# A change to a kernel

A Trainium2 kernel in raw Bass. Each change is traced through the code before it is run; then its result is given, and at the end why.

## The inputs

From the reference program:

~~~python
D_MODEL = 1024
BATCH = 1
SEQ = 2048
DEPTH = 1
F32 = jnp.float32
EPS = 1e-6
N_MEM = 256
D_MIX = D_MODEL
D_A = D_MIX // 4
D_B = D_MIX // 4
D_C = D_MIX // 4
D_D = D_MIX - D_A - D_B - D_C
HG_HEADS = 4
HG_DK = D_A // HG_HEADS
HG_DV = D_A // HG_HEADS
HG_CHUNK = 64
LRU_BLOCKS = 4
LRU_BW = D_B // LRU_BLOCKS
LRU_CONV = 4
LRU_C = 8.0
S5_GROUP = 16
S5_GROUPS = D_C // S5_GROUP
S5_STATE = 64
RW_HEADS = 4
RW_HD = D_D // RW_HEADS
RW_DECAY_LORA = 32
RW_A_LORA = 32
RW_G_LORA = 64
RW_LN_EPS = 64e-5
P_D = 3 * D_D + RW_DECAY_LORA + RW_A_LORA + RW_G_LORA
XA_HEADS = 4
XA_HD = D_MODEL // XA_HEADS
D_FF = 2816
FFN_CONV = 3
IN_SIZES = (D_A, D_A, D_A, D_A, D_B, D_B, D_C, P_D)
P_IN = sum(IN_SIZES)
IN_SPLITS = tuple(int(v) for v in np.cumsum(IN_SIZES)[:-1])
RW_SPLITS = tuple(int(v) for v in np.cumsum((D_D, D_D, D_D, RW_DECAY_LORA, RW_A_LORA, RW_G_LORA))[:-1])
kernel_name = 'hymba_style_hgrn2_rglru_s5_rwkv7_hybrid'
~~~

The reference program's inputs, by name, type and shape:

~~~text
x: float32 [1, 2048, 1024]
mem: float32 [1, 256, 1024]
lb_param: float32 [1, 256]
mix_norm: float32 [1, 1024]
w_in: float32 [1, 1024, 2688]
w_out: float32 [1, 1024, 1024]
hg_norm: float32 [1, 256]
lru_conv_w: float32 [1, 4, 256]
lru_conv_b: float32 [1, 256]
lru_wa: float32 [1, 4, 64, 64]
lru_ba: float32 [1, 4, 64]
lru_wx: float32 [1, 4, 64, 64]
lru_bx: float32 [1, 4, 64]
lru_lam: float32 [1, 4, 64]
lru_norm: float32 [1, 256]
s5_a_re: float32 [1, 16, 64]
s5_a_im: float32 [1, 16, 64]
s5_log_dt: float32 [1, 16]
s5_b_re: float32 [1, 16, 64, 16]
s5_b_im: float32 [1, 16, 64, 16]
s5_c_re: float32 [1, 16, 16, 64]
s5_c_im: float32 [1, 16, 16, 64]
s5_d: float32 [1, 256]
s5_w_glu: float32 [1, 256, 256]
s5_b_glu: float32 [1, 256]
s5_norm: float32 [1, 256]
rw_mu: float32 [1, 896]
rw_w0: float32 [1, 256]
rw_w_up: float32 [1, 32, 256]
rw_a0: float32 [1, 256]
rw_a_up: float32 [1, 32, 256]
rw_g_up: float32 [1, 64, 256]
rw_k_k: float32 [1, 256]
rw_k_a: float32 [1, 256]
rw_r_k: float32 [1, 4, 64]
rw_ln_g: float32 [1, 256]
rw_ln_b: float32 [1, 256]
xa_norm: float32 [1, 1024]
xa_mem_norm: float32 [1, 1024]
xa_wq: float32 [1, 1024, 1024]
xa_wkv: float32 [1, 1024, 2048]
xa_wo: float32 [1, 1024, 1024]
ffn_norm: float32 [1, 1024]
ffn_w_up: float32 [1, 1024, 5632]
ffn_conv_w: float32 [1, 3, 5632]
ffn_conv_b: float32 [1, 5632]
ffn_w_down: float32 [1, 2816, 1024]
final_norm: float32 [1024]
~~~

## The kernel

This version passes the check below. Parts that the changes do not touch are left out, as marked.

~~~python
from contextlib import ExitStack
import concourse.bass as bass
import numpy as np
from concourse import mybir
F32 = mybir.dt.float32
F32R = mybir.dt.float32r
I32 = mybir.dt.int32
ALU = mybir.AluOpType
ACT = mybir.ActivationFunctionType
AX_X = mybir.AxisListType.X
P = 128
SEQ, D_MODEL, N_MEM = 2048, 1024, 256
KT = D_MODEL // P
G2 = 2
TB = 512
NB = SEQ // TB
TC = 128
# ... lines 18 to 23 left out
HD = 64
# ... lines 25 to 34 left out
SCAN = ("q", "k", "cum", "r", "kp", "kk", "b", "csig")
LATE = ("ag", "dg", "bonus", "yb", "yc")
class Signal:
    def __init__(self, sem, n=1, unit=1, seed=0):
        self.sem, self.n, self.unit, self.seed = sem, n, unit, seed
    def at(self, p, k=None, back=0):
        k = self.n if k is None else k + 1
        return self.sem, p * (self.n * self.unit) + ((self.seed - back) * self.n + k) * self.unit
# ... lines 43 to 45 left out
    def __init__(self, engine, sem, p=0, n=0):
        self.engine, self.sem, self.p, self.n, self.k = engine, sem, p, n, 0
    def done(self, instruction, signal=None, k=0):
        if signal is None:
            instruction.then_inc(self.sem, 1)
            self.k += 1
            self.engine.wait_ge(self.sem, self.p * self.n + self.k)
        else:
            instruction.then_inc(signal.sem, 1)
            self.engine.wait_ge(*signal.at(self.p, k))
    def check(self):
        assert self.k == self.n, f"{self.k} instructions of its own in a pass, {self.n} were said"
def load_constants(nc, ctx, mixers, D):
    def sb(name, shape, dt=F32):
        return ctx.enter_context(nc.sbuf_tensor(name, shape, dt))
# ... lines 61 to 69 left out
    C = {"prm": prm, "ident": cst[:, 0:P], "headones": cst[:, P:2 * P], "ones": cst[:, 2 * P:3 * P], "reset": cst[:, 3 * P:],
         "pair_mask": masks[:, 0:2 * P].rearrange("p (m n) -> p m n", m=2),
         "level_mask": masks[:, 2 * P:].rearrange("p (m n) -> p m n", n=HD),
         "lora": lora, "lru_w": lru_w, "loaded": sem("constants_loaded"), "loaded_n": 5 * 16,
# ... lines 74 to 85 left out
    with nc.Block() as block:
        @block.sync
        def _(sp):
            for dst, src in ((prm[:], D["prm"]), (cst[:], D["cst"]), (masks[:], D["masks"]), (lora[:], D["lora"]),
                             (lru_w[:], D["lru_w"])):
                sp.dma_start(dst, src).then_inc(C["loaded"], 16)
        @block.scalar
        def _(act):
            own = Own(act, own_a)
            act.wait_ge(C["loaded"], C["loaded_n"])
            own.done(act.activation(d[5], cols("lru_lam", G2), ACT.Abs))
            own.done(act.activation(d[5], d[5], ACT.Exp, scale=-1.0))
            own.done(act.activation(d[5], d[5], ACT.Ln, bias=1.0))
        @block.vector
        def _(dve):
            own = Own(dve, own_v)
            dve.wait_ge(C["loaded"], C["loaded_n"])
# ... lines 103 to 114 left out
def project_and_prepare(nc, ctx, D, C):
    with ExitStack() as mem:
        def sb(name, shape, dt=F32):
            return mem.enter_context(nc.sbuf_tensor(name, shape, dt))
# ... lines 119 to 135 left out
        T["cum"], T["h"] = T["e"], T["gi"]
# ... lines 137 to 145 left out
        col, ident, headones, ones = C["col"], C["ident"], C["headones"], C["ones"]
# ... lines 147 to 236 left out
        def _(pe):
            for s in (proj_done, vaux_done):
                s.seed_by(pe)
            pe.wait_ge(C["loaded"], C["loaded_n"])
            def turn_block(p):
                pe.wait_ge(*xn_ready.at(p))
                for k in range(KT):
                    if k >= 2:
                        pe.wait_ge(*hn_ready.at(p, k - 2))
                    for j in range(CB):
                        mm = pe.transpose(turn[:, k % 2, j * P:(j + 1) * P], x_t[:, j, k * P:(k + 1) * P], ident)
                    mm.then_inc(turned.sem, 1)
            def run(p, has_next):
# ... lines 250 to 254 left out
                def small_products(n):
# ... lines 256 to 273 left out
                    if n in (16, 17):
                        t = n - 16
                        dve_bank_free(4 + t)
                        for j in range(CB):
                            mm = pe.transpose(aux_v[:, j * P:(j + 1) * P], z[:, 5 + t, 1 + j * P:1 + (j + 1) * P], ident)
                        mm.then_inc(vaux_done.sem, 1)
                def with_tokens_across(m):
                    pe.wait_ge(*proj_out.at(p, TOK + m))
                    pe.wait_ge(*aux_out.at(p, 10 + m - 2))
                    for j in range(CB):
                        mm = pe.transpose(aux_a[:, m % 2, j * P:(j + 1) * P], late_tile(m)[:, j * P:(j + 1) * P], ident)
# ... lines 285 to 310 left out
        def _(act):
# ... lines 312 to 328 left out
            def run(p, has_next):
# ... lines 330 to 379 left out
                own.done(act.activation(T["e"][:], T["e"][:], ACT.Exp, scale=-1.0))
                act.wait_ge(*f_clamped.at(p))
                own.done(act.activation(T["ag"][:], T["ag"][:], ACT.Exp, scale=-1.0))
                for t in range(G2):
                    act.wait_ge(*csig_done.at(p, t))
                    act.activation(T["decay"][:, t], T["gr"][:, t], ACT.Exp, scale=C["log_a"][:, t:t + 1]).then_inc(a_ready.sem, 1)
# ... lines 386 to 421 left out
        def _(dve):
# ... lines 423 to 446 left out
            def run(p, has_next):
# ... lines 448 to 505 left out
                for t in range(G2):
                    own.done(dve.tensor_tensor_scan(T["cum"][:, t], chunk_start, T["e"][:, t], 0.0, ALU.mult, ALU.add))
# ... lines 508 to 532 left out
                dve.wait_ge(*b_root.at(p))
                own.done(dve.reciprocal(T["inv"][:, 0], T["inv"][:, 0]))
                for t in range(G2):
                    own.done(dve.scalar_tensor_tensor(T["h"][:, t], T["h"][:, t], col("lru_norm", t), T["inv"][:, 0],
                                                      ALU.mult, ALU.mult), *((dve_end,) if t else ()))
                own.check()
            mean_square(0)
            scale_block(0)
            gained(0)
            blocks(nc.vector.Fori, run)
def scan_chunks(nc, ctx, D, C):
    with ExitStack() as mem:
        def sb(name, shape, dt=F32):
            return mem.enter_context(nc.sbuf_tensor(name, shape, dt))
        def bank(name, shape):
            return mem.enter_context(nc.psum_tensor(name, shape, F32))
        def sig(name, n=1, unit=1, seed=0):
            return Signal(nc.alloc_semaphore(name), n, unit, seed)
        H = G2 * 2
        NL = len(LEVELS)
        NI = NL - 2
        MID = TC // 2 - 1
        feats = [sb(f"feats{u}", [P, len(SCAN) - 1, G2, TC]) for u in range(2)]
        cs = [sb(f"cs{u}", [P, G2, 1 + TC]) for u in range(2)]
        va = [sb(f"va{u}", [P, G2 * P]) for u in range(2)]
        vd = [sb(f"vd{u}", [P, G2 * P]) for u in range(2)]
        halves = [sb(f"halves{u}", [P, NL, G2, TC]) for u in range(2)]
        e_from = [sb(f"e_from{u}", [P, G2, 1 + TC]) for u in range(2)]
        e_to = [sb(f"e_to{u}", [P, G2, TC]) for u in range(2)]
        kr = [sb(f"kr{u}", [P, G2, 2, TC]) for u in range(2)]
        bk = [sb(f"bk{u}", [P, 2, G2, TC]) for u in range(2)]
        qc = [sb(f"qc{u}", [P, G2, TC]) for u in range(2)]
        kc = [sb(f"kc{u}", [P, G2, TC]) for u in range(2)]
        small = [sb(f"small{u}", [P, 6, G2]) for u in range(2)]
        grow = sb("grow", [P, G2])
        scores_d = [sb(f"scores_d{u}", [P, 3, H, TC]) for u in range(2)]
        diag_a = sb("diag_a", [P, H, HD])
        scores_a = [sb(f"scores_a{u}", [P, H, TC]) for u in range(2)]
        low = sb("low", [P, H, HD])
        corner_d = [sb(f"corner_d{u}", [P, H, HD]) for u in range(2)]
        first = sb("first_off", [P, H, HD])
        off = sb("off", [P, NI, H, HD])
        inv_start = sb("inv_start", [P, H, HD])
        invs = sb("invs", [P, 2, H, HD])
        w = sb("w", [P, H, HD])
        corner_y = sb("corner_y", [P, H, HD])
        inv = [sb(f"inv{u}", [P, H, TC]) for u in range(2)]
        bk_tok = [sb(f"bk_tok{u}", [P, 2, G2, TC]) for u in range(2)]
        kc_tok = [sb(f"kc_tok{u}", [P, G2, TC]) for u in range(2)]
        rhs = sb("rhs", [P, H, HD])
        sa = sb("sa", [P, H, HD])
        state_a = [sb(f"state_a{u}", [P, G2, HD]) for u in range(2)]
        state_d = [sb(f"state_d{u}", [P, G2, HD]) for u in range(2)]
        grown_a = sb("grown_a", [P, G2, HD])
        grown_d = sb("grown_d", [P, G2, HD])
        oy = [sb(f"oy{u}", [P, 2, G2, TC]) for u in range(2)]
        ps_t = bank("ps_t", [P, 2, TB])
        ps_k = bank("ps_k", [P, 2, TB])
        ps_g = bank("ps_g", [P, 2, TB])
        ps_q = bank("ps_q", [P, 2, TB])
        ident, level_mask, pair_mask = C["ident"], C["level_mask"], C["pair_mask"]
        eye = level_mask[:, NI + 1:NI + 2]
        Q, K, CUM, R, KP, KK, B = range(len(SCAN) - 1)
        BR, KPK, KPR = range(3)
        loaded = [sig(f"loaded{u}", 2, 16) for u in range(2)]
        v_loaded = [sig(f"v_loaded{u}", 2, 16) for u in range(2)]
        mids, exp_d, kr_ready = (sig(n) for n in ("mids", "exp_d", "kr_ready"))
        exponents, exp_a, halves_ready = sig("exponents", 2), sig("exp_a", 2), sig("halves_ready")
        exp_qk, qk_ready = sig("exp_qk"), sig("qk_ready")
        t_done, low_out, corner_out = sig("t_done"), sig("low_out"), sig("corner_out")
        first_inv, off_ready = sig("first_inv"), sig("off_ready", NI)
        kinds_done, kinds_out = sig("kinds_done", 2), sig("kinds_out", 3)
# ... lines 605 to 608 left out
        turned_k, tok_out = sig("turned_k"), sig("tok_out", 1, 1, 1)
        pairs_a, scored_a, raw_used = sig("pairs_a", 2), sig("scored_a", 2), sig("raw_used")
        diag_out = sig("diag_out", 1, 1, 1)
# ... lines 612 to 624 left out
        def heads(mask, n):
            return mask.broadcast_to([P, H, n])
# ... lines 627 to 631 left out
        def _(sp):
            for s in stored:
                s.seed_by(sp)
            def load(p, u):
                at = bass.ds(p, 1)
                for dst, src in ((feats[u][:], D["scan"][at, :, 0:len(SCAN) - 1]), (cs[u][:, :, 1:], D["scan"][at, :, len(SCAN) - 1])):
                    names = " ".join("bcd"[:len(src.shape) - 2])
                    sp.dma_start(dst, src.rearrange(f"a p {names} -> (a p) {names}")).then_inc(loaded[u].sem, 16)
# ... lines 640 to 643 left out
            def run(i, k, u, steps, has_b):
# ... lines 645 to 650 left out
                if has_b:
# ... lines 652 to 659 left out
        def _(pool):
# ... lines 661 to 664 left out
            def prepare(p, k, u):
                pool.wait_ge(*loaded[u].at(k))
                q, kk, cum = feats[u][:, Q], feats[u][:, K], feats[u][:, CUM]
                for part in PARTS:
                    for m in part:
                        b = LEVELS[m]
                        (c0, c1), (x0, x1) = sides(cum, b), sides(halves[u][:, m], b)
                        middle = c0[:, :, :, b - 1:b].broadcast_to([P, G2, TC // (2 * b), b])
                        pool.tensor_tensor(x0, middle, c0, ALU.subtract)
                        last = pool.tensor_tensor(x1, c1, middle, ALU.subtract)
                    last.then_inc(exponents.sem, 1)
                for n, part in enumerate(PARTS):
                    pool.wait_ge(*exp_a.at(p, n))
                    for m in part:
                        b = LEVELS[m]
                        (k0, _), (_, q1), (x0, x1) = sides(kk, b), sides(q, b), sides(halves[u][:, m], b)
                        pool.tensor_tensor(x0, x0, k0, ALU.mult)
                        last = pool.tensor_tensor(x1, x1, q1, ALU.mult)
                last.then_inc(halves_ready.sem, 1)
            def run(i, k, u, steps, has_b):
                if steps > 0:
                    n = i + 1
                    pool.wait_ge(*low_out.at(n))
                    pool.wait_ge(*inv_out.at(n - 1)) if has_b else None
                    for m in range(NI):
                        pool.tensor_tensor(off[:, m], low[:], heads(level_mask[:, m + 1:m + 2], HD), ALU.mult).then_inc(off_ready.sem, 1)
                if steps > 1:
                    if has_b:
                        pool.wait_ge(*scored_a.at(i, 1))
                    prepare(i + 2, k + 1, u)
            pool.wait_ge(C["loaded"], C["loaded_n"])
            prepare(0, 0, 0)
            iterations(run)
        @block.scalar
        def _(act):
            act.wait_ge(C["prepared"], 1)
            for s in (cx_out, tok_out, oy_out, diag_out):
                s.seed_by(act)
            def prepare_d(p, u):
                act.wait_ge(*mids.at(p))
                s = small[u]
                for t in range(G2):
                    act.activation(e_from[u][:, t], cs[u][:, t], ACT.Exp, bias=s[:, 0, t:t + 1], scale=DECAY)
                    act.activation(e_to[u][:, t], cs[u][:, t, 1:], ACT.Exp, bias=s[:, 1, t:t + 1], scale=-DECAY)
                act.activation(s[:, 3], s[:, 1], ACT.Exp)
                act.activation(s[:, 4], s[:, 2], ACT.Exp, scale=DECAY).then_inc(exp_d.sem, 1)
            def prepare_a(p, u):
                cum = feats[u][:, CUM]
                act.activation(qc[u][:], cum, ACT.Exp)
                for t in range(G2):
                    act.activation(kc[u][:, t], cum[:, t], ACT.Exp, bias=cum[:, t, TC - 1:TC], scale=-1.0)
                act.activation(small[u][:, 5], cum[:, :, TC - 1], ACT.Exp).then_inc(exp_qk.sem, 1)
            def exp_halves(p, u, n):
                act.wait_ge(*exponents.at(p, n))
                at = slice(0, 3) if n == 0 else slice(3, NL)
                act.activation(halves[u][:, at], halves[u][:, at], ACT.Exp).then_inc(exp_a.sem, 1)
            def triangles_out(n, v):
                act.wait_ge(*t_done.at(n))
                act.activation(low[:].rearrange("p (q t) n -> p q (t n)", q=2), ps_t[:, :, 0:G2 * HD], ACT.Copy).then_inc(low_out.sem, 1)
                act.activation(corner_d[v][0:HD].rearrange("p (q t) n -> p q (t n)", q=2), ps_t[0:HD, :, G2 * HD:2 * G2 * HD],
                               ACT.Copy).then_inc(corner_out.sem, 1)
            def run(i, k, u, steps, has_b):
                n, v = i + 1, 1 - u
                has_a, has_prep = steps > 0, steps > 1
                if has_a:
                    act.wait_ge(*x0_done.at(n))
                    act.activation(invs[:].rearrange("p a h n -> p a (h n)"), ps_g[:, :, 2 * P:], ACT.Copy).then_inc(x0_out.sem, 1)
                if has_b:
                    act.wait_ge(*rhs_done.at(i))
                    act.activation(rhs[:].rearrange("p (q t) n -> p q (t n)", q=2), ps_t[:, :, 2 * G2 * HD:3 * G2 * HD], ACT.Copy,
                                   scale=-1.0).then_inc(rhs_ready.sem, 1)
                if has_b:
                    act.wait_ge(*sa_done.at(i))
                    act.activation(sa[:].rearrange("p h n -> p (h n)"), ps_t[:, 1, 0:H * HD], ACT.Copy).then_inc(sa_ready.sem, 1)
                for level in range(NI - 1):
                    if has_a:
                        act.wait_ge(*x_done.at(n, level))
                        act.activation(invs[:].rearrange("p a h n -> p a (h n)"), ps_g[:, :, 2 * P:], ACT.Copy).then_inc(x_out.sem, 1)
                    if level == 0 and has_b:
                        act.wait_ge(*scored_a.at(i, 1))
                        for j in range(2):
                            last = act.activation(scores_a[u][rows(j), :, rows(j)], diag_a[rows(j)], ACT.Copy)
# ... lines 747 to 759 stand in the diff
                if has_a:
                    act.wait_ge(*x_done.at(n, NI - 1))
                    act.activation(invs[0:HD, 0].rearrange("p h n -> p (h n)"), ps_g[0:HD, 0, 2 * P:], ACT.Copy)
                    for j in range(2):
                        last = act.activation(inv[v][rows(j), :, rows(j)], ps_g[rows(j), 1, 2 * P:].rearrange("p (h n) -> p h n", n=HD), ACT.Copy)
                    last.then_inc(inv_out.sem, 1)
                    if has_prep:
                        triangles_out(n + 1, u)
                    act.wait_ge(*turned_k.at(n))
                    act.activation(bk_tok[v][:].rearrange("p a t n -> p (a t n)"), ps_k[:, 0], ACT.Copy)
                    act.activation(kc_tok[v][:].rearrange("p t n -> p (t n)"), ps_k[:, 1, 0:G2 * TC], ACT.Copy).then_inc(tok_out.sem, 1)
                    act.wait_ge(*cx_done.at(n))
                    act.activation(inv[v][0:HD, :, HD:], ps_g[0:HD, 1, 0:2 * P].rearrange("p (h n) -> p h n", n=HD), ACT.Copy, scale=-1.0).then_inc(cx_out.sem, 1)
            act.wait_ge(*loaded[0].at(0))
            prepare_d(0, 0)
            exp_halves(0, 0, 0)
            exp_halves(0, 0, 1)
            prepare_a(0, 0)
            triangles_out(0, 0)
            iterations(run)
        @block.vector
        def _(dve):
            start = Own(dve, own["start"])
            dve.wait_ge(C["prepared"], 1)
            zeros = [x[u][:] for u in range(2) for x in (state_a, state_d, scores_a, scores_d, inv)]
            for x in (*zeros, diag_a[:], cs[0][:, :, 0:1], cs[1][:, :, 0:1]):
                last = dve.memset(x, 0.0)
            start.done(last)
            dve.wait_ge(C["loaded"], C["loaded_n"])
            states.seed_by(dve)
            def hold(sem, value):
                dve.wait_ge(sem, value)
            def prepare_mid(p, k, u):
                dve.wait_ge(*loaded[u].at(k))
                mid, s = cs[u][:, :, 1 + MID], small[u]
                dve.tensor_scalar(s[:, 0], mid, -DECAY, None, ALU.mult)
                dve.tensor_scalar(s[:, 1], mid, DECAY, None, ALU.mult)
                dve.tensor_tensor(s[:, 2], cs[u][:, :, TC], mid, ALU.subtract).then_inc(mids.sem, 1)
            def prepare_kr(p, u):
                f = feats[u]
                dve.wait_ge(*exp_d.at(p))
                dve.tensor_tensor(kr[u][:, :, 0], f[:, KK], e_from[u][:, :, 0:TC], ALU.mult)
                dve.tensor_tensor(kr[u][:, :, 1], f[:, R], e_from[u][:, :, 1:], ALU.mult)
                dve.tensor_tensor(bk[u][:, 0], f[:, B], e_to[u][:], ALU.mult)
                dve.tensor_tensor(bk[u][:, 1], f[:, KP], e_to[u][:], ALU.mult).then_inc(kr_ready.sem, 1)
            def prepare_qk(p, u):
                f = feats[u]
                dve.wait_ge(*exp_qk.at(p))
                dve.tensor_tensor(qc[u][:], qc[u][:], f[:, Q], ALU.mult)
                dve.tensor_tensor(kc[u][:], kc[u][:], f[:, K], ALU.mult).then_inc(qk_ready.sem, 1)
            def state_steps(i, u):
                me = Own(dve, own["dve_b"], i, 2)
                dve.tensor_tensor(grow[:], small[u][:, 4], small[1 - u][:, 3], ALU.mult)
                me.done(dve.tensor_tensor(grown_a[:], state_a[u][:], small[u][:, 5].rearrange("p (t n) -> p t n", n=1).broadcast_to([P, G2, HD]),
                                          ALU.mult))
                dve.wait_ge(*ds_done.at(i))
                b = ps_t[:, 1]
                me.done(dve.tensor_tensor(grown_d[:], b[:, 2 * P:3 * P].rearrange("p (t n) -> p t n", t=G2), state_d[u][:], ALU.add))
                dve.tensor_tensor(state_a[1 - u][:], b[:, 3 * P:].rearrange("p (t n) -> p t n", t=G2), grown_a[:], ALU.add)
                dve.tensor_tensor(state_d[1 - u][:], grown_d[:], grow[:].rearrange("p (t n) -> p t n", n=1).broadcast_to([P, G2, HD]),
                                  ALU.mult).then_inc(states.sem, 1)
                me.check()
            def kind(v, c, at):
                m = 0 if c == KPK else 1
                mask = pair_mask[:, m:m + 1].bitcast(I32).rearrange("p a (b n) -> p a b n", b=1).broadcast_to([P, 2, G2, TC])
                dve.copy_predicated(scores_d[v][:, c].rearrange("p (q t) n -> p q t n", q=2), mask,
                                    ps_k[:, :, at:at + G2 * TC].rearrange("p q (t n) -> p q t n", t=G2)).then_inc(kinds_out.sem, 1)
            def pick(me, m, at):
                mask = level_mask[:, m:m + 1].bitcast(I32).rearrange("p a (b n) -> p a b n", b=1).broadcast_to([P, 2, G2, HD])
                return dve.copy_predicated(diag_a[:].rearrange("p (q t) n -> p q t n", q=2), mask,
                                           ps_q[:, :, at * P:(at + 1) * P].rearrange("p q (t n) -> p q t n", t=G2))
            def wait_own(me, last):
                last.then_inc(me.sem, 1)
                me.k += 1
                hold(me.sem, me.p * me.n + me.k)
            def start_inverse(n):
                dve.wait_ge(*low_out.at(n))
                me.done(dve.tensor_tensor(first[:], low[:], heads(level_mask[:, 0:1], HD), ALU.mult))
                dve.tensor_tensor(inv_start[:], heads(eye, HD), first[:], ALU.subtract).then_inc(first_inv.sem, 1)
            me = Own(dve, own["dve_a"])
            def run(i, k, u, steps, has_b):
                n, v = i + 1, 1 - u
                has_a, has_prep = steps > 0, steps > 1
                def multiply(level):
                    dve.wait_ge(*y_done.at(n, level))
                    dve.tensor_tensor(w[:], heads(eye, HD), ps_g[:, 0, 0:2 * P].rearrange("p (h n) -> p h n", n=HD),
                                      ALU.subtract).then_inc(w_ready.sem, 1)
                if has_a:
                    hold(*out_done.at(n, back=2))
                    hold(*kinds_done.at(n, 0))
                    kind(v, KPK, 0)
                    kind(v, BR, G2 * TC)
                    multiply(0)
# ... lines 853 to 858 stand in the diff
                    wait_own(me, pick(me, NI + 1, 0))
                    wait_own(me, pick(me, 0, 1))
                    wait_own(me, pick(me, 1, 2))
                    pick(me, 2, 3).then_inc(scored_a.sem, 1)
                if has_b and has_a:
# ... lines 864 to 871 stand in the diff
                    if has_b:
                        dve.wait_ge(*out_done.at(i))
                    prepare_kr(i + 2, u)
                if has_a:
                    multiply(4)
                    dve.wait_ge(*cy_done.at(n))
                    dve.tensor_copy(corner_y[HD:].rearrange("p h n -> p (h n)"), ps_g[HD:, 0, 0:2 * P]).then_inc(cy_out.sem, 1)
                if has_prep:
                    start_inverse(n + 1)
                if has_a:
                    dve.wait_ge(*pairs_a.at(n, 1))
                    dve.tensor_copy(scores_a[v][0:HD, :, HD:].rearrange("p (q t) n -> p q t n", q=2),
                                    ps_q[0:HD, :, 3 * P:].rearrange("p q (t n) -> p q t n", t=G2))
                    hold(*scored_a.at(n, 0))
                    wait_own(me, pick(me, 3, 0))
                    wait_own(me, pick(me, 4, 1))
                    pick(me, 5, 2).then_inc(scored_a.sem, 1)
            prepare_mid(0, 0, 0)
            prepare_kr(0, 0)
            start_inverse(0)
            iterations(run)
        @block.tensor
        def _(pe):
            pe.wait_ge(C["loaded"], C["loaded_n"])
            out_done.seed_by(pe)
            def hold(at):
                pe.wait_ge(*at)
            def blocks():
                return ((j, rows(j)) for j in range(2))
            def new(transposed, half, h):
                return ps_g[rows(half), transposed, 2 * P + h * HD:2 * P + (h + 1) * HD]
            def triangles(n, v):
# ... lines 904 to 906 left out
                for t in range(G2):
                    for q, j in ((0, 0), (1, 1), (0, 1), (1, 0)):
                        pe.matmul(ps_t[rows(j), q, t * HD:(t + 1) * HD], bk[v][rows(q), 0, t, rows(j)], kr[v][rows(q), t, 0, rows(j)],
                                  start=True, stop=True)
                for t in range(G2):
                    for q in range(2):
                        mm = pe.matmul(ps_t[0:HD, q, (G2 + t) * HD:(G2 + t + 1) * HD], bk[v][rows(q), 0, t, 0:HD],
                                       kr[v][rows(q), t, 0, HD:], start=True, stop=True)
                mm.then_inc(t_done.sem, 1)
            def kind(v, c, at):
                for t in range(G2):
                    for q in range(2):
                        mm = pe.matmul(ps_k[:, q, at + t * TC:at + (t + 1) * TC], bk[v][rows(q), 0 if c == BR else 1, t],
                                       kr[v][rows(q), t, 0 if c == KPK else 1], start=True, stop=True)
                return mm
            def first_inverse(n):
                hold(first_inv.at(n))
                hold(cx_out.at(n, back=1))
                for h in range(H):
                    for j, r in blocks():
                        pe.matmul(new(0, j, h), inv_start[r, h], ident[r, r], start=True, stop=True)
                    for j, r in blocks():
                        mm = pe.matmul(new(1, 1 - j, h), ident[r, r], inv_start[r, h], start=True, stop=True)
                mm.then_inc(x0_done.sem, 1)
            def off_times(n, level):
                hold(off_ready.at(n, level))
                hold(x_out.at(n, level - 1) if level else x0_out.at(n))
                for h in range(H):
                    for j, r in blocks():
                        mm = pe.matmul(ps_g[rows(1 - j), 0, h * HD:(h + 1) * HD], off[r, level, h], invs[r, 0, h], start=True, stop=True)
                mm.then_inc(y_done.sem, 1)
            def new_inverse(n, level):
                hold(w_ready.at(n, level))
                last = level == NI - 1
                for h in range(H):
                    for j, r in blocks():
                        if not last or j == 1:
                            pe.matmul(new(0, 1 - j, h), invs[r, 1, h], w[r, h], start=True, stop=True)
                    for j, r in blocks():
                        mm = pe.matmul(new(1, 1 - j if last else j, h), w[r, h], invs[r, 1, h], start=True, stop=True)
                mm.then_inc(x_done.sem, 1)
# ... lines 948 to 957 left out
            def pairs(v, m, at):
                f, x = feats[v], halves[v]
                for t in range(G2):
                    if m == 0:
                        for q in range(2):
                            mm = pe.matmul(ps_q[0:HD, q, at * P + t * HD:at * P + (t + 1) * HD], x[rows(q), m, t, 0:HD], x[rows(q), m, t, HD:],
                                           start=True, stop=True)
                        continue
                    for q, j in ((0, 0), (1, 1), (0, 1), (1, 0)):
                        lhs, rhs_ = (f[rows(q), K, t], f[rows(q), Q, t]) if m is None else (x[rows(q), m, t],) * 2
                        mm = pe.matmul(ps_q[rows(j), q, at * P + t * HD:at * P + (t + 1) * HD], lhs[:, rows(j)], rhs_[:, rows(j)],
                                       start=True, stop=True)
                return mm
            def right_sides(i, k, u):
                hold(states.at(i, back=1))
                hold(v_loaded[u].at(k))
                hold(kinds_out.at(i))
                def to(q, t):
                    return ps_t[:, q, 2 * P + t * HD:2 * P + (t + 1) * HD]
                for t in range(G2):
                    for q in range(2):
                        pe.matmul(to(q, t), scores_d[u][:, KPK, slot(q, t)], vd[u][:, head(q, t)], start=t == 0, stop=False,
                                  skip_group_check=True)
                for t in range(G2):
                    for q in range(2):
                        mm = pe.matmul(to(q, t), kr[u][rows(q), t, 0], state_d[u][rows(q), t], start=False, stop=True, skip_group_check=True)
                mm.then_inc(rhs_done.sem, 1)
            def solved(i, u):
                hold(rhs_ready.at(i))
                hold(cx_out.at(i))
                for h in range(H):
                    mm = pe.matmul(ps_t[:, 1, h * HD:(h + 1) * HD], inv[u][:, h], rhs[:, h], start=True, stop=True)
                mm.then_inc(sa_done.sem, 1)
            def grown(i, u):
                hold(sa_ready.at(i))
                hold(tok_out.at(i))
                for t in range(G2):
                    for q in range(2):
                        pe.matmul(ps_t[rows(q), 1, 3 * P + t * HD:3 * P + (t + 1) * HD], kc_tok[u][:, t, rows(q)], va[u][:, head(q, t)],
                                  start=True, stop=True)
                for t in range(G2):
                    for q in range(2):
                        to = ps_t[rows(q), 1, 2 * P + t * HD:2 * P + (t + 1) * HD]
# ... lines 1001 to 1014 stand in the diff
                        mm = pe.matmul(ps_t[rows(q), 0, (part * G2 + t) * TC:(part * G2 + t + 1) * TC],
# ... lines 1016 to 1021 stand in the diff
                kind(v, BR, G2 * TC).then_inc(kinds_done.sem, 1)
            def run(i, k, u, steps, has_b):
                n, v = i + 1, 1 - u
                has_a, has_prep = steps > 0, steps > 1
                if has_a:
                    hold(corner_out.at(n))
                    first_inverse(n)
                if has_b:
                    if not has_a:
                        hold(oy_out.at(i, back=1))
                    right_sides(i, k, u)
                if has_a:
                    off_times(n, 0)
                if has_b:
                    solved(i, u)
                if has_a:
                    new_inverse(n, 0)
                    hold(kinds_out.at(n, 1))
                    kind(v, KPR, 0).then_inc(kinds_done.sem, 1)
                    off_times(n, 1)
                    hold(halves_ready.at(n))
                    hold(scored_a.at(n - 1, 1)) if has_b else None
                    hold(qk_ready.at(n))
                    pairs(v, None, 0).then_inc(raw_used.sem, 1)
                    pairs(v, 6, 1)
                    new_inverse(n, 1)
                    pairs(v, 5, 2)
                    pairs(v, 4, 3).then_inc(pairs_a.sem, 1)
                if has_b:
                    grown(i, u)
# ... lines 1052 to 1078 stand in the diff
                if has_prep:
                    first_kinds(n + 1, u)
            triangles(0, 0)
            first_kinds(0, 0)
            iterations(run)
def state_space(nc, ctx, D, C):
    with ExitStack() as mem:
        def sb(name, shape, dt=F32):
            return mem.enter_context(nc.sbuf_tensor(name, shape, dt))
        def sig(name, n=1, unit=1, seed=0):
            return Signal(nc.alloc_semaphore(name), n, unit, seed)
        NG, NP, GC = 16, 64, 16
        L = P // GC
        NS = SEQ // L
        HALF = NS // 2
        STEPS = NS.bit_length() - 1
        NBANK = 8
        raw = sb("s5_raw", [P, 3, NG])
        b_in, c_in = sb("b_in", [P, 2, NG, GC]), sb("c_in", [P, 2, NG, GC])
        d_skip = sb("d_skip", [P, NG])
        sign = sb("sign", [P, 2])
        corner = sb("corner", [P, P])
        w_glu = sb("w_glu", [P, G2, G2, P])
        v = [sb(f"s5_v{n}", [P, NG]) for n in range(8)]
        re, im = sb("pow_re", [P, L + 1, NG]), sb("pow_im", [P, L + 1, NG])
        sre, sim = sb("sgn_re", [P, L + 1, NG]), sb("sgn_im", [P, L + 1, NG])
        simb = sb("sgn_imb", [P, L + 1, NG])
        mr, mi = sb("step_re", [P, 2, NG]), sb("step_im", [P, 2, NG])
        coef = sb("coef", [P, 2, NG, 2])
        b_bar = sb("b_bar", [P, 2, NG, GC])
# ... lines 1109 to 1124 left out
        ident, ones, col = C["ident"], C["ones"], C["col"]
        loaded, u_in = sig("s5_loaded", 7, 16), sig("u_in", 1, 16)
# ... lines 1127 to 1143 left out
        def _(sp):
            for dst, src in ((raw, "s5_raw"), (b_in, "s5_b"), (c_in, "s5_c"), (d_skip, "s5_d"), (sign, "s5_sign"),
                             (corner, "s5_corner"), (w_glu, "s5_glu")):
                sp.dma_start(dst[:], D[src]).then_inc(loaded.sem, 16)
# ... lines 1148 to 1156 left out
        def _(act):
            me = Own(act, own_a)
            act.wait_ge(*loaded.at(0))
            me.done(act.activation(v[0][:], raw[:, 2], ACT.Exp), dt_done)
            act.wait_ge(*decay_arg.at(0))
            me.done(act.activation(v[1][:], v[1][:], ACT.Exp))
# ... lines 1163 to 1191 left out
        def _(dve):
# ... lines 1193 to 1199 left out
            dve.wait_ge(*loaded.at(0))
# ... lines 1201 to 1236 left out
            def wide(x):
                return x.rearrange("p (g c) -> p g c", c=1).broadcast_to([P, NG, GC])
# ... lines 1239 to 1251 left out
            def make_step(n):
# ... lines 1253 to 1264 left out
                me.done(tt(step[n % 2][:].rearrange("p g (a m) -> p g a m", a=2),
                           corner[:].rearrange("p (b a m) -> p b a m", a=2, b=1).broadcast_to([P, NG, 2, NP]),
                           c.rearrange("p g (a b) -> p g a b", b=1).broadcast_to([P, NG, 2, NP]), MUL), m_ready, n)
            make_step(0)
            for n in range(4):
                dve.wait_ge(*t_done.at(0, n))
                for g in range(4 * n, 4 * n + 4):
                    last = stt(taps[:, g], ident, d_skip[:, g:g + 1], ps[:, n, g % 4 * P:(g % 4 + 1) * P], MUL, ADD)
# ... lines 1273 to 1312 left out
        def _(pe):
            pe.wait_ge(C["loaded"], C["loaded_n"])
            pe.wait_ge(*u_grouped.at(0))
            u4 = gate[:].rearrange("p h (g m) -> p h g m", g=NG)
            for n in range(NBANK):
                for g in (2 * n, 2 * n + 1):
                    for half in range(2):
                        at = (g % 2 * 2 + half) * P
                        mm = pe.transpose(ps[:, n, at:at + P], u4[:, half, g], ident)
                mm.then_inc(u_turned.sem, 1)
            pe.wait_ge(*loaded.at(0))
# ... lines 1324 to 1334 left out
            for n in range(4):
                pe.wait_ge(*u_out.at(0, 4 + n))
                for g in range(4 * n, 4 * n + 4):
                    mm = pe.transpose(ps[:, 4 + n, g % 4 * P:(g % 4 + 1) * P], w_p[:, g].rearrange("p s c -> p (s c)"), ident)
# ... lines 1339 to 1365 left out
            for n in range(NBANK):
                half, t, j = n // 4, n // 2 % 2, n % 2 * 4
                pe.wait_ge(*y_out.at(0, max(n, 4 * half + 3)))
                for k in range(4):
                    mm = pe.transpose(ps[:, n, k * P:(k + 1) * P], y_sub[:, half, j + k, t * P:(t + 1) * P], ident)
# ... lines 1371 to 1384 left out
def mix_out(nc, ctx, D, C):
    with ExitStack() as mem:
        def sb(name, shape, dt=F32):
            return mem.enter_context(nc.sbuf_tensor(name, shape, dt))
# ... lines 1389 to 1407 left out
        loaded = [sig(f"m_loaded{u}", 3, 16) for u in range(2)]
# ... lines 1409 to 1411 left out
        S = {n: sig("m_" + n, 1, 1, seed) for n, seed in names.items()}
# ... lines 1413 to 1426 left out
        def _(sp):
            def load(p, u):
                at = bass.ds(p, 1)
                sp.dma_start(oy[u][:], D["oy"][at].rearrange("a p k t n -> (a p) k t n")).then_inc(loaded[u].sem, 16)
                sp.dma_start(late[u][:], D["late"][at, :, 0:3].rearrange("a p k t n -> (a p) k t n")).then_inc(loaded[u].sem, 16)
                sp.dma_start(whole[u][:, G2:3 * G2].rearrange("p (k t) n -> p k t n", t=G2),
                             D["late"][at, :, 3:5].rearrange("a p k t n -> (a p) k t n")).then_inc(loaded[u].sem, 16)
            def load_x(p, u):
                sp.dma_start(x_t[u][:], D["x"][bass.ds(p * TC, TC)]).then_inc(x_loaded[u].sem, 16)
            def hold(at):
                sp.wait_ge(*at)
                sp.sem_inc(sp_hold, 1)
# ... lines 1439 to 1504 left out
        def _(act):
            def fin_sq(p, u, i):
                act.wait_ge(*loaded[u].at(i))
# ... lines 1508 to 1591 left out
def attend_memory(nc, ctx, D, C):
    with ExitStack() as mem:
        def sb(name, shape, dt=F32):
            return mem.enter_context(nc.sbuf_tensor(name, shape, dt))
# ... lines 1596 to 1603 left out
        ident, col, cols = C["ident"], C["col"], C["cols"]
        with ExitStack() as pre:
# ... lines 1606 to 1630 left out
            with nc.Block() as block:
# ... lines 1632 to 1688 left out
                def _(pe):
                    pe.wait_ge(*m_scaled.at(0))
                    for k in range(KT):
                        for j in range(MT):
                            mm = pe.transpose(ps[:, k, j * P:(j + 1) * P], m_t[:, j, k * P:(k + 1) * P], ident)
# ... lines 1694 to 1751 left out
        S = {n: sig("s3_" + n) for n in names}
# ... lines 1753 to 1771 left out
            def hold(at):
                sp.wait_ge(*at)
                sp.sem_inc(own["sp_hold"], 1)
# ... lines 1775 to 1799 left out
        def _(pe):
            def turn(ps, src, ready, dones, p):
                pe.wait_ge(*S[ready].at(p))
                for b in range(2):
                    for k in range(4):
                        mm = pe.transpose(ps[:, b, k * P:(k + 1) * P], src[:, (4 * b + k) * P:(4 * b + k + 1) * P], ident)
# ... lines 1806 to 1845 left out
        def _(act):
# ... lines 1847 to 1857 left out
            def parts(i, c, has_two_before, has_before, has_next, has_two_next):
# ... lines 1859 to 1862 left out
                for h in range(XA_HEADS):
                    s = ps_s[:, h // 2, h % 2 * N_MEM:(h % 2 + 1) * N_MEM]
                    last = act.activation(prob[:, h], s, ACT.Exp, bias=top[:, h:h + 1], scale=SCALE,
# ... lines 1866 to 1882 left out
        def _(dve):
# ... lines 1884 to 1895 left out
            def gain(name, b):
                return cols(name, KT)[:, 4 * b:4 * b + 4].rearrange("p (k n) -> p k n", n=1).broadcast_to([P, 4, TC])
# ... lines 1898 to 1916 left out
            def parts(i, c, has_two_before, has_before, has_next, has_two_next):
# ... lines 1918 to 1928 left out
                dve.tensor_tensor(prob[:], prob[:], total[:].rearrange("p (h m) -> p h m", m=1).broadcast_to([P, XA_HEADS, N_MEM]),
# ... lines 1930 to 1950 left out
def gated_mlp(nc, ctx, D, C):
    with ExitStack() as mem:
        def sb(name, shape, dt=F32):
            return mem.enter_context(nc.sbuf_tensor(name, shape, dt))
# ... lines 1955 to 1958 left out
        UP, DOWN, ITEMS = 0, FF_T, 2 * FF_T + 2
# ... lines 1960 to 1975 left out
        loaded = [sig(f"ring_in{u}", ITEMS // 2, 16, 1) for u in range(2)]
# ... lines 1977 to 1999 left out
        def _(sp):
            for s in loaded:
# ... lines 2002 to 2007 left out
            def load_up(p, f, u):
                dst = slot(p, UP + f, u).rearrange("p (g n) -> p g n", g=2)
                sp.dma_start(dst, D["w_up"][bass.ds(f, 1)].rearrange("a p g n -> (a p) g n")).then_inc(loaded[u].sem, 16)
            def load_hn(p, u):
                dst = slot(p - 1, HN + u, u).rearrange("p (k n) -> p k n", n=TB)
                src = D["h3t"][u * KT // 2:(u + 1) * KT // 2, :, bass.ds(p * TB, TB)]
                sp.dma_start(dst, src.rearrange("k p n -> p k n")).then_inc(loaded[u].sem, 16)
            for u in range(2):
                sp.dma_start(loads[:, u].rearrange("p (k n) -> p k n", n=TB),
                             D["h3t"][u * KT // 2:(u + 1) * KT // 2, :, 0:TB].rearrange("k p n -> p k n")).then_inc(loaded[u].sem, 16)
# ... lines 2018 to 2020 left out
            def run(p, has_next):
# ... lines 2022 to 2025 left out
                for f in range(FF_T):
# ... lines 2027 to 2029 left out
                    sp.dma_start(slot(p, down(f, has_next), f % 2)[:, 0:D_MODEL], D["w_down"][f]).then_inc(loaded[f % 2].sem, 16)
# ... lines 2031 to 2076 left out
        def _(act):
            act.sem_inc(high.sem, 2 * FF_T)
            up_out.seed_by(act)
            def take(p, index, u, dst, n):
                act.wait_ge(*loaded[u].at(p, index))
# ... lines 2082 to 2222 left out
    at, n = {}, 0
    for name, a in parts.items():
        at[name] = n
        n += a.shape[1]
    return np.ascontiguousarray(np.concatenate(list(parts.values()), 1)), at
def constants():
    t = np.arange(P)
    heads = (t[:, None] // HD == t[None] // HD)
    reset = np.broadcast_to((np.arange(TB) % TC != 0), (P, TB))
    cst = np.concatenate([np.eye(P), heads, np.ones((P, P)), reset], 1).astype(np.float32)
    s, t = t[:, None], t[None]
    pairs = np.concatenate([s < t, s <= t], 1)
    s, t = s % HD, t[:, :HD]
    levels = [(s // (2 * b) == t // (2 * b)) & (s % (2 * b) < b) & (t % (2 * b) >= b) for b in LEVELS[:0:-1]] + [s == t]
    return cst, np.concatenate([pairs, *levels], 1).astype(np.float32)
def lay_out(i):
# ... lines 2239 to 2255 left out
    a["s5_raw"] = np.stack([stack([x.T, x.T]) for x in (i["s5_a_re"][0], i["s5_a_im"][0],
                                                        np.broadcast_to(i["s5_log_dt"][0][:, None], (16, HD)))], 1)
# ... lines 2258 to 2274 left out
    a["final_gain"] = np.broadcast_to(i["final_norm"], (P, D_MODEL))
# ... lines 2276 to 2278 left out
def build(nc, D):
    with ExitStack() as ctx:
        with ExitStack() as mixers:
            C = load_constants(nc, ctx, mixers, D)
# ... lines 2283 to 2301 left out
~~~

## The check

Each version is built for the chip and then run in the instruction-level simulator with its race detector on. The run must end, and the outputs must be finite and agree with the reference within bounds. A version can fail by a data race, a semaphore race, a deadlock, NaN or inf, wrong values, a read of memory that it has not written, or a refusal by the build. The simulator fills memory that was never written with NaN and refuses most reads of bytes that still belong to an earlier tile.

## Change 1, to the kernel above

~~~diff
--- before.py
+++ after.py
@@ -747,13 +747,14 @@
                         last.then_inc(diag_out.sem, 1)
                     if level == 0 and has_prep:
                         exp_halves(i + 2, u, 0)
-                    if level == 1 and has_b:
+                    if level == 1 and has_prep:
+                        act.wait_ge(*loaded[u].at(k + 1))
+                        prepare_d(i + 2, u)
+                    if level == 2 and has_b:
                         act.wait_ge(*out_done.at(i))
                         act.wait_ge(*stored[u].at(k, back=1))
                         act.activation(oy[u][:].rearrange("p k t n -> p (k t n)"), ps_t[:, 0], ACT.Copy).then_inc(oy_out.sem, 1)
                     if level == 2 and has_prep:
-                        act.wait_ge(*loaded[u].at(k + 1))
-                        prepare_d(i + 2, u)
                         exp_halves(i + 2, u, 1)
                     if level == 3 and has_prep:
                         prepare_a(i + 2, u)
@@ -853,6 +854,8 @@
                     prepare_qk(n, v)
                     hold(*kinds_done.at(n, 1))
                     kind(v, KPR, 0)
+                    if has_prep:
+                        prepare_mid(i + 2, k + 1, u)
                     multiply(1)
                     hold(*pairs_a.at(n, 0))
                     hold(*diag_out.at(n, back=1))
@@ -864,8 +867,6 @@
                     state_steps(i, u)
                 if has_a:
                     multiply(2)
-                if has_prep:
-                    prepare_mid(i + 2, k + 1, u)
                 if has_a:
                     multiply(3)
                 if has_prep:
@@ -1001,14 +1002,15 @@
                         pe.matmul(to, bk_tok[u][:, 1, t, rows(q)], vd[u][:, head(q, t)], start=True, stop=False)
                         mm = pe.matmul(to, bk_tok[u][:, 0, t, rows(q)], sa[:, slot(q, t)], start=False, stop=True)
                 mm.then_inc(ds_done.sem, 1)
-            def outputs(i, u):
+            def outputs_of_state(i, u):
                 hold(qk_ready.at(i))
-                hold(diag_out.at(i))
                 for part, state, x in ((0, state_a[u], qc[u]), (1, state_d[u], None)):
                     for t in range(G2):
                         for q in range(2):
                             pe.matmul(ps_t[rows(q), 0, (part * G2 + t) * TC:(part * G2 + t + 1) * TC], state[rows(q), t],
                                       kr[u][rows(q), t, 1] if part else x[rows(q), t], start=part == t == 0, stop=False, skip_group_check=True)
+            def outputs(i, u):
+                hold(diag_out.at(i))
                 for part, t, lhs, scores in [(part, t, lhs, scores) for t in range(G2)
                                              for part, lhs, scores in ((0, va, scores_a[u]), (1, sa, scores_d[u][:, BR]), (1, vd, scores_d[u][:, KPR]))]:
                     for q in range(2):
@@ -1016,6 +1018,14 @@
                                        sa[:, slot(q, t)] if lhs is sa else lhs[u][:, head(q, t)], scores[:, slot(q, t)],
                                        start=False, stop=True, skip_group_check=True)
                 mm.then_inc(out_done.sem, 1)
+            def turn_tokens(n, v):
+                hold(kinds_out.at(n, 2))
+                for m in range(2):
+                    for t in range(G2):
+                        pe.transpose(ps_k[:, 0, (2 * m + t) * TC:(2 * m + t + 1) * TC], bk[v][:, m, t], ident)
+                for t in range(G2):
+                    mm = pe.transpose(ps_k[:, 1, t * TC:(t + 1) * TC], kc[v][:, t], ident)
+                mm.then_inc(turned_k.sem, 1)
             def first_kinds(n, v):
                 hold(tok_out.at(n, back=1))
                 kind(v, KPK, 0)
@@ -1052,27 +1062,23 @@
                 if has_a:
                     off_times(n, 2)
                 if has_b:
+                    outputs_of_state(i, u)
+                if has_a:
+                    new_inverse(n, 2)
+                if has_b:
                     outputs(i, u)
                 if has_a:
-                    new_inverse(n, 2)
-                    hold(kinds_out.at(n, 2))
-                    hold(qk_ready.at(n))
-                    for m in range(2):
-                        for t in range(G2):
-                            pe.transpose(ps_k[:, 0, (2 * m + t) * TC:(2 * m + t + 1) * TC], bk[v][:, m, t], ident)
-                    for t in range(G2):
-                        mm = pe.transpose(ps_k[:, 1, t * TC:(t + 1) * TC], kc[v][:, t], ident)
-                    mm.then_inc(turned_k.sem, 1)
                     off_times(n, 3)
                     hold(scored_a.at(n, 0))
                     pairs(v, 3, 0)
                     pairs(v, 2, 1)
                     new_inverse(n, 3)
+                    turn_tokens(n, v)
                     off_times(n, 4)
+                    pairs(v, 1, 2)
                     new_inverse(n, 4)
                     if has_prep:
                         triangles(n + 1, u)
-                    pairs(v, 1, 2)
                     pairs(v, 0, 3).then_inc(pairs_a.sem, 1)
                     corner_times(n)
                     corner_inverse(n, v)
~~~

### Trace

1. Hunks in order.
 - ACT: `prepare_d(i + 2, u)` and its `loaded[u]` wait move from level 2 to level 1. The `oy` copy from `ps_t[:, 0]` moves from level 1 to level 2.
 - DVE: `prepare_mid(i + 2, k + 1, u)` moves from after `multiply(2)` to after `kind(v, KPR, 0)`, before `multiply(1)`. It touches `cs[u]`, `small[u]` rows 0 to 2 and `mids`.
 - DVE: the old call is removed.
 - PE: `outputs` splits into `outputs_of_state` (holds `qk_ready`) and `outputs` (holds `diag_out`); both use `ps_t` bank 0.
 - PE: new `turn_tokens` holds `kinds_out.at(n, 2)`, writes `ps_k` and increments `turned_k`.
 - PE: the run order changes. State products come before `new_inverse(n, 2)` and `outputs` after it. Token turns follow `new_inverse(n, 3)`, and `pairs(v, 1, 2)` precedes `new_inverse(n, 4)`.

2. ACT's `oy` copy: does its later place starve anyone? At level 2 ACT first takes `x_done(n, 2)` and increments `x_out`, then waits `out_done(i)`. PE issues `outputs(i, u)` right after `new_inverse(n, 2)`, with no hold on anything ACT does later: `diag_out.at(i)` is raised at ACT level 0. PE's next `off_times(n, 3)` needs `x_out` at level 2, which is already raised. That cycle does not exist.

3. DVE's earlier wait: can `dve.wait_ge(*loaded[u].at(k))` inside `prepare_mid` block `multiply(1)` for ever? The load loop of SP is left out. However, ACT at level 0 runs `exp_halves(i + 2, u, 0)`, which waits `exponents` for chunk i+2. The pool raises that in `prepare` only after the same `loaded[u]`. ACT must pass this before level 1 in the old code as well, so the load cannot depend on the later `oy_out(i)` or on `out_done(i)`. It arrives without DVE's `multiply(1)`, because `x_out` of level 1 on ACT stands behind that wait. No deadlock shows from the printed lines.

4. `small[u]` rows. Take i=0, u=0, n=1, v=1, in the first trip with `has_b`, `has_a` and `has_prep` all true. `small[0]` holds chunk 0 and `small[1]` chunk 1. Writers and readers:
 - `prepare_mid(2, k + 1, 0)` on DVE writes rows 0, 1 and 2 of `small[0]`.
 - `prepare_d(2, 0)` on ACT writes `s[:, 3]` and `s[:, 4]` of `small[0]`, and `e_from[0]` and `e_to[0]`.
 - `state_steps(0, 0)` on DVE reads `small[u][:, 4]`, `small[1 - u][:, 3]` and `small[u][:, 5]`.
 Rows 0 to 2 of chunk 0 were last read by ACT's `prepare_d(0, 0)`, and DVE took `exp_d` for chunk 0 in `prepare_kr`. Those overwrites are ordered. `e_from[0]` and `e_to[0]` were read by DVE in `prepare_kr(0, 0)`, which precedes the new `mids` increment on DVE; ACT waits `mids`. The question is row 4: is the read by `dve.tensor_tensor(grow[:], small[u][:, 4], small[1 - u][:, 3], ALU.mult)` finished before ACT overwrites it?

5. Old order for row 4. DVE ran `state_steps(i, u)`, then `multiply(2)`, then `prepare_mid`, whose last instruction increments `mids`. ACT's `act.wait_ge(*mids.at(p))` therefore came after the read of row 4. The Trainium skill's PSUM page calls the VectorE queue strict FIFO, and inside `state_steps` the wait on DVE's own semaphore after `grown_a` stands behind `grow`. The `mids` wait was a protecting edge.

6. New order for row 4. DVE runs `kind(v, KPR, 0)`, `prepare_mid(2, …)` with the `mids` increment, `multiply(1)`, `hold(*pairs_a.at(n, 0))`, `hold(*diag_out.at(n, back=1))`, four picks, then `state_steps(0, 0)` with the read of row 4. So `mids` for chunk 2 is met before the read is issued. The other waits ACT passes before `prepare_d(2, 0)` are:
 - `x0_done(1)`, from PE's first inverse.
 - `rhs_done(0)` and `sa_done(0)`, from PE before `new_inverse(n, 0)`.
 - `x_done(1, 0)`, `scored_a.at(0, 1)` (chunk 0's last pick, one trip back) and `exponents(2, 0)` from the pool.
 - `x_done(1, 1)`, from PE's `new_inverse(n, 1)`. That holds `w_ready(n, 1)`, raised by `multiply(1)`, which is before the picks on DVE.
 - `loaded[0]`.
 None stands after `state_steps(0, 0)`. In fact the picks need `pairs_a(n, 0)`, which PE raises only after `new_inverse(n, 1)`, so ACT is released no later in PE's order than DVE's picks.

7. Could the opposite order hold by some wait, the write before the read? DVE takes `exp_d` for chunk 2 only in `prepare_kr(i + 2, u)`, after `multiply(3)`. `diag_out.at(n, back=1)` is chunk 0's level-0 copy, before `prepare_d` on ACT. So neither order holds: ACT's write `act.activation(s[:, 4], s[:, 2], ACT.Exp, …)` and DVE's read of the same [128, 2] bytes of `small[0]` are unordered. A hidden wait in SP's loads cannot close it, because DVE's own `prepare_mid` must pass the same `loaded[u]` before it reaches `state_steps`. The middle trip i=7, u=1 has the same lists with `small[1]`; the last trips without `has_prep` do not write it.

8. Row 5 of `small[u]` is written by `prepare_a` at level 3, after `x_done(n, 3)`. That needs `w_ready(n, 3)` from `multiply(3)`, after `state_steps`. Ordered.

9. PE remainder. `turn_tokens` drops `hold(qk_ready.at(n))`, but PE already holds it before `pairs(v, None, 0)`. `kinds_out.at(n, 2)` is kept, so `ps_k` is free. `pairs(v, 1, 2)` writes `ps_q` columns 2P to 3P after `scored_a.at(n, 0)`, so the first picks are done; DVE's next picks wait `pairs_a(n, 1)`, raised after `pairs(v, 0, 3)`. `outputs_of_state` writes `ps_t` bank 0 after `solved` held `rhs_ready`, so ACT's `rhs` copy is finished, and `state_a[u]` was covered by `states` in `right_sides`. Its readers on DVE use bank 1 only. The `stop=False` group continues in `outputs` on the same engine; `new_inverse` between them writes `ps_g`, another bank.

10. Weighing. The PE changes close. The moved `prepare_mid` drops the `mids` edge from the `grow` read of `small[u][:, 4]` to ACT's overwrite. That pair is unordered on every trip with `has_b` and `has_prep`. Wrong decay in the state could follow where ACT gets there first, but the race detector is expected to report the unordered pair first. The forecast is a data race in SBUF on `small`.

Verdict before the run: it fails with a data race (chance of passing: 5 in 100).

### Result

The version failed with a data race.

~~~text
RaceCondition: Single-core race (core 0)
READ(small0) without proper synchronization with prior op WRITE(small0) which is Activation instruction #392, but this READ is only synchronized with Activation instructions through #384.
Prior Instruction I-4391 : ACT Activation out=[dt.float32@small0_set+8:[[12, 128], [1, 2]]] in=[dt.float32@small0_set+4:[[12, 128], [1, 2]], 0, -0.6065306597126334, 0] func=ActivationFunctionType.Exp  update:S[exp_d]++1
Current Instruction I-5189 : DVE TensorTensor out=[dt.float32@grow_set:[[2, 128], [1, 2]]] in=[dt.float32@small0_set+8:[[12, 128], [1, 2]], dt.float32@small1_set+6:[[12, 128], [1, 2]]] op=AluOpType.mult 
~~~

## Trying a fix

Steps 4 to 7 found it: I-4391, ACT's row 4 write at `small0_set+8`, is unordered with I-5189, DVE's `grow` read. Its `mids` increment must follow that read; moving `grow` before `prepare_mid` supplies this and keeps the earlier preparation.

~~~diff
--- before.py
+++ after.py
@@ -811,5 +811,4 @@
             def state_steps(i, u):
                 me = Own(dve, own["dve_b"], i, 2)
-                dve.tensor_tensor(grow[:], small[u][:, 4], small[1 - u][:, 3], ALU.mult)
                 me.done(dve.tensor_tensor(grown_a[:], state_a[u][:], small[u][:, 5].rearrange("p (t n) -> p t n", n=1).broadcast_to([P, G2, HD]),
                                           ALU.mult))
@@ -855,4 +854,6 @@
                     hold(*kinds_done.at(n, 1))
                     kind(v, KPR, 0)
+                    if has_b:
+                        dve.tensor_tensor(grow[:], small[u][:, 4], small[1 - u][:, 3], ALU.mult)
                     if has_prep:
                         prepare_mid(i + 2, k + 1, u)
~~~

ACT's `mids` wait again orders its row 4 write after the read. Row 3 of the other buffer is covered by the previous trip's `exp_d` wait. The own waits between trips cover reuse of `grow`, and those in `state_steps` cover its result; their count stays two. No wait is added, so no new cycle arises. The left-out SP lines and a second race in the reordered PE work remain the risks, and weigh little. Chance of passing: 88 in 100.

The patched version passed the check.

The run confirms that ordering `grow` before `mids` clears the race and that none follows in the simulator; the patched version was not run on a chip. The patch cures the fault, adds no wait and gives up no part of the change: `mids` only follows one more VectorE instruction. "must follow that read" is too strong, since another wait placed after the read could order ScalarE's write too. No hunk was tested alone.

## Why change 1 failed

`small[u]` is shared by chunks i and i+2, so one engine may overwrite chunk i's row only after a wait that stands behind every read of it on the other engine. The printed waits give this rule: an increment on a compute instruction covers the compute that its own queue did before it. Before the change, `mids` came after `state_steps` on the VectorE queue.

A chip could be harmed too (not run): the Trainium skill's big-picture page calls unsynchronised access by independent engines a real hazard, and where ScalarE's write lands first, `grow` would take row 4 of chunk i+2.

The trace in hindsight. The forecast was right. Steps 5 to 7 decided it. Step 7 places `diag_out` before `prepare_d`, and this agrees with the message: six activations of `prepare_d`, one `x_out` copy and one `exp_halves`, counted back from #392, make #384 likely the copy that raises `diag_out`.

Step 3 argues falsely: "because `x_out` of level 1 on ACT stands behind that wait". `multiply(1)` waits `y_done(n, 1)`, and `off_times(n, 1)` holds `x_out` of level 0, which ScalarE raises before `exp_halves`. So the argument does not show that the load arrives without `multiply(1)`; SP's deciding lines are left out. The patched version keeps `prepare_mid` before `multiply(1)`, and its run ends, which settles the doubt for the simulator.

The PE changes in step 9 also stand in the patched version.

To carry over. When a preparation step for chunk i+2 is moved earlier on one engine, list every read or write of chunk i in the reused buffer on that engine that its signal used to follow, and check that this signal or another wait still orders each against the other engine's overwrite.
